# A change to a kernel

A Trainium2 kernel in Tile. Each change is traced through the code before it is run; then its result is given, and at the end why.

## The inputs

From the reference program:

~~~python
D_MODEL = 1024
BATCH = 1
SEQ = 512
DEPTH = 2
CHUNK = 64
Q_BLOCK = 128
N_MEM = 256
HEAD_DIM = 64
EPS = 1e-6
A_HEADS = D_MODEL // (2 * HEAD_DIM)
IDX_HEADS = 8
IDX_DIM = 64
TOPK_MAX = 256
B_VDIM = 2 * HEAD_DIM
B_HEADS = D_MODEL // (2 * B_VDIM)
C_HEADS = D_MODEL // HEAD_DIM
C_BAND = 9
REL_CLIP = 256
T5_BUCKETS = 32
T5_MAX_DIST = 128
T5_HEADS = A_HEADS + B_HEADS
M_HEADS = 4
M_DIM = 128
D_FF = 2816
kernel_name = 'hybrid_chunk_causal_encoder'
~~~

The reference program's inputs, by name, type and shape:

~~~text
x: float32 [1, 512, 1024]
mem: float32 [1, 256, 1024]
t5_bias: float32 [32, 12]
l0_ffn1_norm: float32 [1024]
l0_ffn1_wg: float32 [1024, 2816]
l0_ffn1_wu: float32 [1024, 2816]
l0_ffn1_wd: float32 [2816, 1024]
l0_mix_norm: float32 [1024]
l0_w_in: float32 [1024, 3656]
l0_a_q_norm: float32 [64]
l0_a_k_norm: float32 [64]
l0_idx_k_norm: float32 [64]
l0_b_q_norm: float32 [64]
l0_b_k_norm: float32 [64]
l0_b_lq1: float32 [64]
l0_b_lk1: float32 [64]
l0_b_lq2: float32 [64]
l0_b_lk2: float32 [64]
l0_b_subln: float32 [128]
l0_w_out: float32 [1024, 1024]
l0_mem_norm: float32 [1024]
l0_mem_src_norm: float32 [1024]
l0_mem_wq: float32 [1024, 512]
l0_mem_wkv: float32 [1024, 1024]
l0_mem_q_norm: float32 [128]
l0_mem_k_norm: float32 [128]
l0_mem_wo: float32 [512, 1024]
l0_ffn2_norm: float32 [1024]
l0_ffn2_wg: float32 [1024, 2816]
l0_ffn2_wu: float32 [1024, 2816]
l0_ffn2_wd: float32 [2816, 1024]
l1_ffn1_norm: float32 [1024]
l1_ffn1_wg: float32 [1024, 2816]
l1_ffn1_wu: float32 [1024, 2816]
l1_ffn1_wd: float32 [2816, 1024]
l1_mix_norm: float32 [1024]
l1_w_in: float32 [1024, 3072]
l1_c_q_norm: float32 [64]
l1_c_k_norm: float32 [64]
l1_c_rel_bias: float32 [513, 16]
l1_w_out: float32 [1024, 1024]
l1_mem_norm: float32 [1024]
l1_mem_src_norm: float32 [1024]
l1_mem_wq: float32 [1024, 512]
l1_mem_wkv: float32 [1024, 1024]
l1_mem_q_norm: float32 [128]
l1_mem_k_norm: float32 [128]
l1_mem_wo: float32 [512, 1024]
l1_ffn2_norm: float32 [1024]
l1_ffn2_wg: float32 [1024, 2816]
l1_ffn2_wu: float32 [1024, 2816]
l1_ffn2_wd: float32 [2816, 1024]
~~~

## The kernel

This version passes the check below. Parts that the changes do not touch are left out, as marked.

~~~python
import math
from contextlib import ExitStack
import numpy as np
import concourse.bass as bass
import concourse.tile as tile
from concourse import mybir
from concourse.masks import make_identity
F32 = mybir.dt.float32
F32R = mybir.dt.float32r
BF = mybir.dt.bfloat16
AF = mybir.ActivationFunctionType
OP = mybir.AluOpType
AX = mybir.AxisListType.X
PSUM = bass.MemoryType.PSUM
P = 128
S = 512
D = 1024
F = 2816
KB = D // P
FB = F // P
QB = S // P
NMEM = 256
# ... lines 23 to 30 left out
GAP_S = 600
GAP_PT = 2600
GAP_PV = 600
GAP_IDX = 2000
TOP_A = 2
# ... lines 36 to 47 stand in the diff
        c = next(gemm, "end") if live else None
        if c == "end":
            live = False
            c = None
        return c
    for gap in att:
        if gap is None:
            assert pull() is not None
        else:
            while gap > 0:
                c = pull()
# ... lines 59 to 64 stand in the diff
    def __init__(self, tc, ctx, I):
        self.tc, self.nc, self.I = tc, tc.nc, I
        nc = self.nc
        pool = lambda name, bufs, **kw: ctx.enter_context(tc.tile_pool(name=name, bufs=bufs, **kw))
        self.const = pool("const", 1)
        self.xp = pool("xp", 1)
        self.wp = pool("wp", 2)
        self.ps = pool("ps", 4, space=PSUM)
        self.small = pool("small", 2)
        self.dram = pool("dram", 1, space=bass.MemoryType.DRAM)
        self.ident = self.const.tile([P, P], F32, name="ident")
        make_identity(nc, self.ident)
        self.identb = self.const.tile([P, P], BF, name="identb")
        nc.vector.tensor_copy(self.identb, self.ident)
        self.ones = self.const.tile([P, 1], F32, name="ones")
        nc.vector.memset(self.ones, 1.0)
        self.mhalf = self.const.tile([P, 8], F32, name="mhalf")
        nc.vector.memset(self.mhalf, -0.5)
        cols = I["cols"].shape[1]
# ... lines 84 to 90 stand in the diff
        return self.cols[:, a:a + n]
    def bank(self, tag):
        return self.ps.tile([P, 512], F32, name="ps_" + tag, tag=tag)
    def bank2(self):
        self.pflip ^= 1
        return self.bank("pa" if self.pflip else "pb")
    def wload(self, src, n):
        nc = self.nc
        with self.tc.high_priority():
            w = self.wp.tile([P, 1024], F32, name="wf", tag="wf")
            nc.sync.dma_start(w[:, :n], src)
            wh = self.wp.tile([P, 1024], F32R, name="wh", tag="wh")
            nc.scalar.activation(wh[:, :n], w[:, :n], AF.Copy)
            wl = self.wp.tile([P, 1024], F32R, name="wl", tag="wl")
            self.wcount += 1
            eng = nc.gpsimd if self.wshare and self.wcount % self.wshare == 0 else nc.vector
            eng.tensor_sub(wl[:, :n], w[:, :n], wh.bitcast(F32)[:, :n])
        return wh, wl
    def xtile(self):
        return self.xp.tile([P, S], F32, name="x", tag="x", bufs=KB)
    def park_x(self):
# ... lines 112 to 124 stand in the diff
        xh = self.xp.tile([P, S], F32R, name="xh", tag="xs", bufs=2 * KB)
        nc.scalar.activation(xh, x, AF.Copy, scale=g)
        xl = self.xp.tile([P, S], F32R, name="xl", tag="xs", bufs=2 * KB)
        nc.vector.scalar_tensor_tensor(xl, x, g, xh.bitcast(F32), op0=OP.mult, op1=OP.subtract)
        return xh, xl
    def square(self, acc, x, n, pool=None):
        nc = self.nc
        if acc is None:
            acc = (pool or self.xp).tile([P, S], F32, name="acc", tag="acc", bufs=1)
            nc.scalar.activation(acc[:, :n], x, AF.Square)
        else:
            sq = self.xp.tile([P, S], F32, name="sq", tag="sq", bufs=2)
            nc.scalar.activation(sq[:, :n], x, AF.Square)
# ... lines 138 to 149 stand in the diff
    def stats(self, acc, nb):
        nc = self.nc
        p = self.bank("pb")
        for i in range(nb):
            nc.tensor.matmul(p[:, i:i + 1], acc[:, i * P:(i + 1) * P], self.ones, start=True, stop=True)
        v = self.small.tile([P, 4], F32, name="v", tag="v")
        nc.vector.tensor_scalar(v[:, :nb], p[:, :nb], 1.0 / D, EPS, op0=OP.mult, op1=OP.add)
        r = self.small.tile([P, 4], F32, name="r", tag="r")
        self.rsqrt(r[:, :nb], v[:, :nb], nb)
        return v, r
    def ffn(self, pre):
        nc, I = self.nc, self.I
# ... lines 162 to 168 stand in the diff
            def gated(pp):
                gs = tp.tile([P, S], F32, name="gs", tag="gs")
                nc.vector.tensor_mul(gs, pp[0], R)
                t = tp.tile([P, S], F32, name="t", tag="t")
                nc.scalar.activation(t, gs, AF.Tanh, scale=0.5)
                w = tp.tile([P, S], F32, name="w", tag="t")
                nc.vector.scalar_tensor_tensor(w, t, 1.0, gs, op0=OP.add, op1=OP.mult)
# ... lines 176 to 180 left out
                nc.scalar.activation(hh, h, AF.Copy)
                hl = hp.tile([P, S], F32R, name="hl", tag="H", bufs=2 * FB)
                nc.vector.tensor_sub(hl, h, hh.bitcast(F32))
                H.append((hh, hl))
# ... lines 185 to 196 stand in the diff
                    continue
                if f == 1:
                    p = self.bank2()
                    for i in range(QB):
                        nc.tensor.transpose(p[:, i * P:(i + 1) * P], r[:, i:i + 1].to_broadcast([P, P]), self.ident)
                    R = tp.tile([P, S], F32, name="R", tag="R", bufs=1)
                    nc.vector.tensor_copy(R, p)
                    gated(first)
                gated(pp)
                if f == 3 and self.mem_r is None:
                    self.mem_stats()
            for d in range(KB):
                p = self.bank2()
                n = 0
                for c, nb in ((0, 8), (8, 8), (16, 6)):
                    wh, wl = self.wload(I[pre + "wd"][d, :, c * P:(c + nb) * P], nb * P)
                    for j in range(nb):
                        for a, b in ((wh, 0), (wl, 0), (wh, 1)):
                            nc.tensor.matmul(p, a[:, j * P:(j + 1) * P], H[c + j][b], start=n == 0, stop=n == 3 * FB - 1)
# ... lines 216 to 251 stand in the diff
        deep = 1024 // width
        banks += [self.bank("pa") for _ in range(QB // per)]
        for kp in range(KB // deep):
            wh, wl = self.wload(src[kp], 1024)
            for i in range(QB):
                o = (i % per) * width
                for kk in range(deep):
                    k = deep * kp + kk
                    for a, b in ((0, wh), (0, wl), (1, wh)):
                        nc.tensor.matmul(banks[i // per][:, o:o + width], xs[k][a][:, i * P:(i + 1) * P],
                                         b[:, kk * width:(kk + 1) * width],
                                         start=(k == 0 and a == 0 and b is wh and o == 0),
                                         stop=(k == KB - 1 and a == 1 and i % per == per - 1))
                yield 1300
    def head_norm(self, t, epsv, dh, mp):
        nc = self.nc
        h = 512 // dh
        sq = self.xp.tile([P, S], F32, name="sq", tag="sq", bufs=2)
        nc.scalar.activation(sq, t, AF.Square)
        ss = self.small.tile([P, 8], F32, name="ss", tag="ss", bufs=4)
        nc.vector.tensor_reduce(ss[:, :h], sq.rearrange("p (h d) -> p h d", d=dh), axis=AX, op=OP.add)
        n = h // len(epsv)
        for c, e in enumerate(epsv):
            nc.vector.tensor_scalar(ss[:, c * n:(c + 1) * n], ss[:, c * n:(c + 1) * n], 1.0 / dh, e, op0=OP.mult, op1=OP.add)
        f = self.small.tile([P, 8], F32, name="f", tag="f", bufs=4)
        self.rsqrt(f[:, :h], ss[:, :h], h)
        t3 = t.rearrange("p (h d) -> p h d", d=dh)
        nc.gpsimd.tensor_mul(t3, t3, f[:, :h].unsqueeze(2).to_broadcast([P, h, dh]))
    def raw(self, banks, mp):
        out = []
        with self.tc.high_priority():
            for b in banks:
                t = mp.tile([P, S], F32, name="qk", tag="qk", bufs=self.qkbufs)
                self.nc.scalar.copy(t, b)
                out.append(t)
        return out
    def heads(self, banks, v, mp):
        out = self.raw(banks, mp)
        with self.tc.high_priority():
            for i, t in enumerate(out):
                self.head_norm(t, [v[:, i:i + 1]], 64, mp)
        return out
    def values(self, banks, r, dh, mp):
        nc, out = self.nc, []
        with self.tc.high_priority():
            for i, b in enumerate(banks):
                t = mp.tile([P, 1024], F32R, name="vp", tag="vp", bufs=self.vbufs)
                t3 = t.rearrange("p (h d) -> p h d", d=2 * dh)
                p3 = b.rearrange("p (h d) -> p h d", d=dh)
                nc.scalar.activation(t3[:, :, :dh], p3, AF.Copy, scale=r[:, i:i + 1])
                nc.vector.scalar_tensor_tensor(t3[:, :, dh:], p3, r[:, i:i + 1], t3.bitcast(F32)[:, :, :dh],
                                               op0=OP.mult, op1=OP.subtract)
                out.append(t)
        return out
    def var_rstd(self, acc):
        v, r = self.stats(acc, QB)
        e = self.small.tile([P, 4], F32, name="epsv", tag="epsv")
        self.nc.vector.tensor_scalar(e, v, EPS, None, op0=OP.mult)
        return e, r
# ... lines 311 to 321 left out
    def make_k(self, kn, o, gcol):
# ... lines 323 to 326 left out
        for z in (0, 1):
            mine, other = slice(z * 64, z * 64 + 64), slice(64 - z * 64, 128 - z * 64)
            kh, kl = self.kz[z]
# ... lines 330 to 334 left out
    def logits(self, q, k, z, masks=None, blocks=range(QB)):
        nc = self.nc
        out, shared = {}, None
        for i in blocks:
            n = max(256, (i + 1) * P)
            if i < 2:
                if shared is None:
                    shared = self.bank("pb")
                bank, o = shared, i * 256
            else:
                bank, o = self.bank("pb"), 0
# ... lines 346 to 353 left out
    def softmax_exp(self, lg, bias, mp):
        nc = self.nc
        m = self.small.tile([P, 4], F32, name="m", tag="m", bufs=4)
        rs = self.small.tile([P, 4], F32, name="rs", tag="rs", bufs=4)
        es = []
        for i in range(QB):
            n = (i + 1) * P
            bank, o = lg[i]
# ... lines 362 to 379 left out
        b = mp.tile([P, S], F32, name="bias", tag="bias", bufs=2)
# ... lines 381 to 383 left out
    def attend64(self, qk, vp, vbase, base, gcol, biasname, o_tiles, mp, masks=None):
# ... lines 385 to 407 left out
        for j in (0, 1):
# ... lines 409 to 414 left out
            for z in (0, 1):
                h = 2 * (base + j) + z
                bias = self.bias_tile(biasname, h, mp)
                es, rs = self.softmax_exp(self.logits(q, k, z, masks), bias, mp)
# ... lines 419 to 428 left out
    def done(self, o):
        self.outs.append(o)
    def attend_diff(self, qk, vp, base, gcol, biasname, o_tiles, nlam, subln, mp):
        nc = self.nc
        def finish(e, es0, h, o):
# ... lines 434 to 445 left out
            sq = self.xp.tile([P, S], F32, name="osq", tag="sq", bufs=2)
# ... lines 447 to 462 left out
        for j in (0, 1):
# ... lines 464 to 467 left out
            last = self.unfinished()
# ... lines 469 to 472 left out
            bias = self.bias_tile(biasname, 8 + h, mp)
            e0, s0 = self.softmax_exp(self.logits(q, k, 0), bias, mp)
            next(last, None)
            yield GAP_S
            e1, s1 = self.softmax_exp(self.logits(q, k, 1), bias, mp)
# ... lines 478 to 490 left out
    def index_scores(self, sc, iq, ikt, coef, mp):
# ... lines 492 to 494 left out
        for j in range(4):
            q = self.make_q(iq, j * P)
            yield GAP_QK
            for z in (0, 1):
                h = 2 * j + z
                lg = self.logits(q, ikt, z, blocks=range(1, QB))
                for i in range(1, QB):
                    n = (i + 1) * P
                    bank, o = lg[i]
# ... lines 504 to 516 left out
        for _ in range(16):
# ... lines 518 to 527 left out
    def index_gemm(self, banks, xs):
        nc = self.nc
        wh, wl = self.wload(self.I["l0_w_ikw"], 1024)
# ... lines 531 to 537 left out
    def index_keys(self, out, p, epsv, r, mp):
        nc = self.nc
        raw = self.xp.tile([72, S], F32, name="ikraw", tag="sq", bufs=2)
# ... lines 541 to 548 left out
        sq = self.xp.tile([P, QB * 64], F32, name="iksq", tag="sq", bufs=2)
# ... lines 550 to 552 left out
        nc.vector.tensor_reduce(ss, s3, axis=AX, op=OP.add)
# ... lines 554 to 570 left out
        kh = mp.tile([P, S], F32R, name="ikh", tag="ikh", bufs=1)
        nc.scalar.activation(kh, p, AF.Copy, scale=g)
        kl = mp.tile([P, S], F32R, name="ikl", tag="ikl", bufs=1)
        nc.vector.scalar_tensor_tensor(kl, p, g, kh.bitcast(F32), op0=OP.mult, op1=OP.subtract)
# ... lines 575 to 579 left out
        self.nc.vector.scalar_tensor_tensor(g, self.col(q), scale, self.col(k), op0=OP.mult, op1=OP.mult)
# ... lines 581 to 594 left out
    def mem_kv(self, pre, mp):
        nc = self.nc
        gain = self.col(pre + "mem_src_norm")
        banks = [[self.bank("pa") for _ in range(2)] for _ in range(2)]
        tiles = []
        for k in range(KB):
            wh, wl = self.wload(self.I[pre + "mem_wkv"][k], 1024)
            m = mp.tile([P, NMEM], F32, name="mem", tag="mem", bufs=2)
            nc.sync.dma_start(m, self.I["memT"][k * P:(k + 1) * P, :])
            g = gain[:, k:k + 1]
            mh = mp.tile([P, NMEM], F32R, name="mh", tag="mh", bufs=2)
            nc.scalar.activation(mh, m, AF.Copy, scale=g)
            ml = mp.tile([P, NMEM], F32R, name="ml", tag="ml", bufs=2)
            nc.vector.scalar_tensor_tensor(ml, m, g, mh.bitcast(F32), op0=OP.mult, op1=OP.subtract)
            for i in range(2):
                for c in range(2):
                    for n, (a, b) in enumerate(((mh, wh), (mh, wl), (ml, wh))):
                        nc.tensor.matmul(banks[c][i], a[:, i * P:(i + 1) * P], b[:, c * 512:(c + 1) * 512],
                                         start=(k == 0 and n == 0), stop=(k == KB - 1 and n == 2))
                yield 1300
        kn, vp = [], []
        for i in range(2):
            t = mp.tile([P, S], F32, name="qk", tag="qk", bufs=self.qkbufs)
            nc.scalar.copy(t, banks[0][i])
            kn.append(t)
            t = mp.tile([P, 1024], F32R, name="vp", tag="vp", bufs=self.vbufs)
            t3 = t.rearrange("p (h d) -> p h d", d=256)
            p3 = banks[1][i].rearrange("p (h d) -> p h d", d=P)
            r = self.mem_r[:, i:i + 1]
            nc.scalar.activation(t3[:, :, :P], p3, AF.Copy, scale=r)
            nc.vector.scalar_tensor_tensor(t3[:, :, P:], p3, r, t3.bitcast(F32)[:, :, :P], op0=OP.mult, op1=OP.subtract)
            vp.append(t)
        for i in range(2):
            self.head_norm(kn[i], [self.mem_epsv[:, i:i + 1]], P, mp)
        self.memkv = (kn, vp)
    def mem_keys(self, pre, mp):
        nc = self.nc
        kn, vp = self.memkv
        gcol = self.gain_col(pre + "mem_q_norm", pre + "mem_k_norm", float(P) ** -0.5)
        kh = mp.tile([P, 4 * NMEM], F32R, name="mkh", tag="vp", bufs=self.vbufs)
        kl = mp.tile([P, 4 * NMEM], F32R, name="mkl", tag="vp", bufs=self.vbufs)
        for hp in range(2):
            p = self.bank("pb")
            for hh in range(2):
                for i in range(2):
                    h = 2 * hp + hh
                    nc.tensor.transpose(p[:, hh * 256 + i * P:hh * 256 + (i + 1) * P], kn[i][:, h * P:(h + 1) * P], self.ident)
            sl = slice(hp * 512, hp * 512 + 512)
            nc.scalar.activation(kh[:, sl], p, AF.Copy, scale=gcol)
            nc.vector.scalar_tensor_tensor(kl[:, sl], p, gcol, kh.bitcast(F32)[:, sl], op0=OP.mult, op1=OP.subtract)
        return kh, kl, vp
    def mem_stats(self):
        nc = self.nc
        with ExitStack() as ctx:
            mp = ctx.enter_context(self.tc.tile_pool(name="ms", bufs=2))
            acc = None
            for k in range(KB):
                m = mp.tile([P, NMEM], F32, name="mem", tag="mem", bufs=4)
                nc.sync.dma_start(m, self.I["memT"][k * P:(k + 1) * P, :])
                acc = self.square(acc, m, NMEM, mp)
            v, r = self.stats(acc, 2)
            self.mem_r = self.const.tile([P, 2], F32, name="mem_r")
            nc.vector.tensor_copy(self.mem_r, r[:, 0:2])
            self.mem_epsv = self.const.tile([P, 2], F32, name="mem_epsv")
            nc.vector.tensor_scalar(self.mem_epsv, v[:, 0:2], EPS, None, op0=OP.mult)
# ... lines 660 to 678 stand in the diff
            kcol = slice(h * NMEM, (h + 1) * NMEM)
            for ip in range(2):
                p = self.bank("pb")
                for ii in range(2):
                    i = 2 * ip + ii
# ... lines 684 to 696 stand in the diff
            for i in range(QB):
                sl = es[i // 2][:, (i % 2) * 256:(i % 2) * 256 + 256]
                nc.vector.tensor_scalar(sl, sl, rc[:, i:i + 1], None, op0=OP.mult)
            return es
        def turn(es):
            for j in range(2):
                p = self.bank("pb")
                for i in range(QB):
                    o = (i % 2) * 256 + j * P
                    nc.tensor.transpose(p[:, i * P:(i + 1) * P], es[i // 2][:, o:o + P], self.ident)
                nc.scalar.copy(self.pz[2 * j][0], p)
                nc.vector.tensor_sub(self.pz[2 * j][1], p, self.pz[2 * j][0].bitcast(F32))
        def values(h, vp):
            p = self.bank("pb")
            c = 0
            for j in range(2):
                a, b = self.pz[2 * j]
                vh = vp[j][:, 2 * h * P:(2 * h + 1) * P]
                vl = vp[j][:, (2 * h + 1) * P:(2 * h + 2) * P]
                for s, t in ((vh, a), (vl, a), (vh, b)):
                    nc.tensor.matmul(p, s, t, start=c == 0, stop=c == 5)
                    c += 1
            oh = self.xp.tile([P, S], F32R, name="oh", tag="xs", bufs=2 * KB)
            nc.scalar.copy(oh, p)
            ol = self.xp.tile([P, S], F32R, name="ol", tag="xs", bufs=2 * KB)
# ... lines 722 to 759 stand in the diff
        pair = lambda n, w: tuple(mp.tile([P, w], F32R, name=n + c, tag=n + c, bufs=1) for c in "hl")
        self.wshare = WSHARE
        self.qz = [mp.tile([P, S], F32R, name="qz%d" % z, tag="qz%d" % z, bufs=1) for z in (0, 1)]
        self.kz = [pair("kz%d" % z, S) for z in (0, 1)]
# ... lines 764 to 767 left out
            nc.gpsimd.memset(t[:, 0:P].bitcast(F32), 0.0)
        self.outs = []
        self.pend = None
        return mp
# ... lines 772 to 778 stand in the diff
                oh = self.xp.tile([P, S], F32R, name="oh", tag="xs", bufs=2 * KB)
                nc.scalar.copy(oh, o)
                ol = self.xp.tile([P, S], F32R, name="ol", tag="xs", bufs=2 * KB)
# ... lines 782 to 794 stand in the diff
    def mixer0(self):
        pre, I = "l0_", self.I
        with ExitStack() as ctx:
            self.qkbufs, self.vbufs, self.ebufs = 12, 8, 2
            mp = self.open_mixer(ctx, pre)
            xs, acc = self.xs, self.acc
            os = self.park_x()
            w = I[pre + "w_in"]
            nlam = self.lam()
            ga = self.gain_col(pre + "a_q_norm", pre + "a_k_norm", 64 ** -0.5)
            gb = self.gain_col(pre + "b_q_norm", pre + "b_k_norm", 64 ** -0.5)
            sub = self.small.tile([P, 1], F32, name="subg", tag="gcol", bufs=6)
            self.nc.vector.tensor_scalar(sub, self.col(pre + "b_subln"), 1.0 - LAMBDA_INIT, None, op0=OP.mult)
            ready = []
            def gemm():
                b = []
                yield from self.gemm_nat(b, w[0], xs)
                iq = self.raw(b, mp)
                b = []
                yield from self.index_gemm(b, xs)
                v, r = self.var_rstd(acc)
                ready.append((iq, b[0], v, r))
                b = []
                self.wshare = WS[0]
                yield from self.gemm_nat(b, w[1], xs)
                bqk = self.heads(b, v, mp)
                b = []
                self.wshare = WS[1]
                yield from self.gemm_nat(b, w[2], xs)
                bv = self.values(b, r, P, mp)
                ready.append((bqk, bv))
                b = []
                self.wshare = WS[2]
                yield from self.gemm_nat(b, w[3], xs)
                bqk = self.heads(b, v, mp)
                ready.append((bqk, bv))
                b = []
                self.wshare = WS[3]
                yield from self.gemm_nat(b, w[4], xs)
                aqk = self.heads(b, v, mp)
                b = []
                self.wshare = WS[4]
                yield from self.gemm_nat(b, w[5], xs)
                av = self.values(b, r, 64, mp)
                ready.append((aqk, av))
                b = []
                yield from self.gemm_nat(b, w[6], xs)
# ... lines 842 to 848 stand in the diff
                iq, p, v, r = ready[0]
                yield from self.index_keys(ik, p, v, r, mp)
                yield from self.index_scores(sc, iq, *ik, mp)
                yield from self.wait(ready, 1)
# ... lines 853 to 871 stand in the diff
        with ExitStack() as ctx:
            self.qkbufs, self.vbufs, self.ebufs = 12, 8, 2
            mp = self.open_mixer(ctx, pre)
            xs, acc = self.xs, self.acc
            os = self.park_x()
            w = I[pre + "w_in"]
            g = self.gain_col(pre + "c_q_norm", pre + "c_k_norm", 64 ** -0.5)
            ready = []
            def gemm():
                v = None
                for half in (0, 1):
                    b = []
                    yield from self.gemm_nat(b, w[3 * half], xs)
                    if v is None:
                        v, r = self.var_rstd(acc)
                    qk = self.heads(b, v, mp)
                    b = []
                    yield from self.gemm_nat(b, w[3 * half + 1], xs)
                    vv = self.values(b, r, 64, mp)
                    ready.append((qk, vv))
                    b = []
                    yield from self.gemm_nat(b, w[3 * half + 2], xs)
                    qk = self.heads(b, v, mp)
                    ready.append((qk, vv))
                yield from self.mem_kv(pre, mp)
                yield from self.mix_out(I[pre + "w_out"], list(range(KB)), os, mp)
            def att():
                for n in range(4):
                    yield from self.wait(ready, n)
                    if n == 0:
# ... lines 902 to 908 stand in the diff
        self.load_x()
        for layer in (0, 1):
            self.ffn("l%d_ffn1_" % layer)
            (self.mixer0, self.mixer1)[layer]()
            self.ffn("l%d_ffn2_" % layer)
        for d in range(KB):
            self.nc.sync.dma_start(out[d * P:(d + 1) * P, :], self.x[d])
COLS = {}
def _layout(inp):
    a = {k: np.asarray(v) for k, v in inp.items()}
    out = {}
    def blocks(w):
        k, n = w.shape
        return np.ascontiguousarray(w.reshape(k // P, P, n // P, P).transpose(2, 1, 0, 3).reshape(n // P, P, k))
    def wide(parts):
        w = np.stack(parts)
        c = w.shape[0]
        return np.ascontiguousarray(w.reshape(c, KB // 2, 2, P, 512).transpose(0, 1, 3, 2, 4).reshape(c, KB // 2, P, 1024))
    out["xT"] = np.ascontiguousarray(a["x"][0].T)
    out["memT"] = np.ascontiguousarray(a["mem"][0].T)
    cols, n = [], 0
    def col(name, v):
        nonlocal n
        COLS[name] = (n, v.shape[1])
        n += v.shape[1]
        cols.append(v)
    for l in (0, 1):
        pre = "l%d_" % l
        for f in ("ffn1_", "ffn2_"):
            col(pre + f + "norm", a[pre + f + "norm"].reshape(KB, P).T)
            out[pre + f + "wg"] = blocks(a[pre + f + "wg"])
            out[pre + f + "wu"] = blocks(a[pre + f + "wu"])
            out[pre + f + "wd"] = blocks(a[pre + f + "wd"])
        for g in ("mix_norm", "mem_norm", "mem_src_norm"):
            col(pre + g, a[pre + g].reshape(KB, P).T)
        for g in ("mem_q_norm", "mem_k_norm"):
# ... lines 945 to 952 stand in the diff
            if pre + key == "l0_w_out":
                m = np.concatenate([m[512:], m[:512]])
            kp = m.shape[0] // 256
            out[pre + key] = np.ascontiguousarray(
                m.reshape(kp, 2, P, 2, 4, P).transpose(3, 0, 2, 1, 4, 5).reshape(2, kp, P, 1024))
    col("l0_b_subln", a["l0_b_subln"].reshape(1, P).T)
    out["cols"] = np.ascontiguousarray(np.concatenate(cols, axis=1))
    w = a["l0_w_in"]
    chunk = lambda parts: np.concatenate([w[:, o:o + n] for o, n in parts], axis=1)
    out["l0_w_in"] = wide([chunk(c) for c in L0_CHUNKS])
    ikw = np.zeros((D, P), w.dtype)
    ikw[:, :72] = w[:, 2048:2120]
    out["l0_w_ikw"] = blocks(ikw)[0]
    w = a["l1_w_in"]
    out["l1_w_in"] = wide([chunk(c) for c in L1_CHUNKS])
    lqk = np.concatenate([a["l0_b_lq1"], a["l0_b_lk1"], a["l0_b_lq2"], a["l0_b_lk2"]])
    out["lqk"] = np.ascontiguousarray(np.broadcast_to(lqk, (P, 256)))
    rel = 384 + np.arange(P)[:, None] - np.arange(S)[None, :]
    dist = np.abs(rel)
    bucket = np.where(dist < 8, dist, 8 + np.searchsorted(np.array([12, 16, 23, 32, 46, 64, 91]), dist, side="right"))
    bucket = bucket + 16 * (rel < 0)
    out["bias0"] = np.ascontiguousarray(a["t5_bias"][bucket].transpose(2, 0, 1))
    b1 = a["l1_c_rel_bias"][np.clip(rel, -256, 256) + 256].transpose(2, 0, 1)
    out["bias1"] = np.ascontiguousarray(b1)
    return out
def kernel(**inputs):
    import concourse.bacc as bacc
    from concourse.bass_utils import run_bass_kernel_spmd
    arrays = _layout(inputs)
    nc = bacc.Bacc("TRN2", target_bir_lowering=False, num_devices=1)
    I = {k: nc.dram_tensor(k, v.shape, mybir.dt.from_np(v.dtype), kind="ExternalInput").ap() for k, v in arrays.items()}
    out = nc.dram_tensor("yT", (D, S), F32, kind="ExternalOutput").ap()
    with tile.TileContext(nc, schedule_with_timeline_sim=True) as tc:
        with ExitStack() as ctx:
            ctx.enter_context(tc.manual_schedule(engines={mybir.EngineType.PE}))
            Encoder(tc, ctx, I).run(out)
    res = run_bass_kernel_spmd(nc, [arrays], core_ids=[0])
    return np.ascontiguousarray(res.results[0]["yT"].T)[None]
~~~

## The check

Each version is built for the chip and then run in the instruction-level simulator with its race detector on. The run must end, and the outputs must be finite and agree with the reference within bounds. A version can fail by a data race, a semaphore race, a deadlock, NaN or inf, wrong values, a read of memory that it has not written, or a refusal by the build. The simulator fills memory that was never written with NaN and refuses most reads of bytes that still belong to an earlier tile. Tile gives a tile its slot at its first write; tiles of one tag take their slots in the order in which the code first writes them, while other ready work may be reordered; a deadlock over slots is found when the kernel is built. The race detector takes semaphore waits and drains, with what follows from them, as order. Queue order serves between TensorE's matmuls and transposes, except in the row-tile case below; on another engine it does not order a compute instruction's write after an earlier compute instruction's read, whatever the distance. It also counts as data races, when nothing orders them, two engines on one PSUM bank and 32-partition quadrant, reads included; two matmuls from different row tiles of one tiling mode into one bank and quadrant; and two Pool instructions in which different Q7 cores both read or both write the same 16 partitions, the cores being counted from each operand's start partition. A wait on an engine's compute instruction covers its earlier compute instructions. Most reads of SBUF or PSUM bytes last written under another tensor's name are refused, padding included.

## Change 1, to the kernel above

~~~diff
--- before.py
+++ after.py
@@ -36,12 +36,15 @@
 TOP_B = 2
 WS = (2, 2, 2, 2, 2, 2, 2, 2)
 GAP_NORM = 3900
+X_Q = 1500
+X_S = 2000
+X_T = 1200
 LAMBDA_INIT = 0.8 - 0.6 * math.exp(0.0)
 L0_CHUNKS = [[(1536, 512)], [(2120, 256), (2632, 256)], [(3144, 512)], [(2376, 256), (2888, 256)],
              [(0, 256), (512, 256)], [(1024, 512)], [(256, 256), (768, 256)]]
 L1_CHUNKS = [[(0, 256), (1024, 256)], [(2048, 512)], [(256, 256), (1280, 256)],
              [(512, 256), (1536, 256)], [(2560, 512)], [(768, 256), (1792, 256)]]
-def weave(gemm, att):
+def weave(gemm, att, over):
     live = True
     def pull():
         nonlocal live
@@ -59,6 +62,7 @@
                 if c is None:
                     break
                 gap -= c
+    over()
     for _ in gemm:
         pass
 class Encoder:
@@ -84,7 +88,8 @@
         self.cols = self.const.tile([P, cols], F32, name="cols")
         nc.sync.dma_start(self.cols, I["cols"])
         self.pflip = self.wcount = self.wshare = 0
-        self.x = []
+        self.x = [None] * KB
+        self.left = 0
         self.mem_r = None
     def col(self, name):
         a, n = COLS[name]
@@ -112,13 +117,13 @@
         self.parked = self.dram.tile([KB, P, S], F32, name="parked", tag="parked", bufs=2)
         for d in range(KB):
             self.nc.sync.dma_start(self.parked[d], self.x[d])
-        self.x = None
+        self.x = [None] * KB
         return [self.xtile() for _ in range(KB)]
     def load_x(self):
         for d in range(KB):
             t = self.xtile()
             self.nc.sync.dma_start(t, self.I["xT"][d * P:(d + 1) * P, :])
-            self.x.append(t)
+            self.x[d] = t
             self.made(d, t)
     def split(self, x, g):
         nc = self.nc
@@ -138,12 +143,14 @@
             nc.gpsimd.tensor_add(acc[:, :n], acc[:, :n], sq[:, :n])
         return acc
     def made(self, k, x):
-        if k == 0:
-            self.xs, self.acc = [], None
+        if self.left == 0:
+            self.xs, self.order, self.acc, self.left = [None] * KB, [], None, KB
             self.norm = self.norms.pop(0) if self.norms else None
+        self.left -= 1
         if self.norm is None:
             return
-        self.xs.append(self.split(x, self.col(self.norm)[:, k:k + 1]))
+        self.order.append(k)
+        self.xs[k] = self.split(x, self.col(self.norm)[:, k:k + 1])
         self.acc = self.square(self.acc, x, S)
     def rsqrt(self, out, v, n):
         self.nc.gpsimd.tensor_tensor(out, v, self.mhalf[:, :n], op=OP.pow)
@@ -162,7 +169,7 @@
         with ExitStack() as ctx:
             hp = ctx.enter_context(self.tc.tile_pool(name=pre + "h", bufs=1))
             tp = ctx.enter_context(self.tc.tile_pool(name=pre + "t", bufs=2))
-            xs, acc = self.xs, self.acc
+            xs, order, acc = self.xs, self.order, self.acc
             self.wshare = 0
             R = None
             H = []
@@ -185,12 +192,12 @@
             for f in range(FB):
                 ws = [self.wload(src[f], 1024) for src in (I[pre + "wg"], I[pre + "wu"])]
                 pp = [self.bank2(), self.bank2()]
-                for ks in ((range(KB - 1), [KB - 1]) if f == 0 else (range(KB),)):
+                for ks in ((order[:KB // 2], order[KB // 2:KB - 1], order[KB - 1:]) if f == 0 else (order,)):
                     for (wh, wl), p in zip(ws, pp):
-                        for k in ks:
-                            for a, b in ((wh, 0), (wl, 0), (wh, 1)):
+                        for a, b in ((wh, 0), (wh, 1), (wl, 0)):
+                            for k in ks:
                                 nc.tensor.matmul(p, a[:, k * P:(k + 1) * P], xs[k][b],
-                                                 start=k == 0 and a is wh and b == 0, stop=k == KB - 1 and b == 1)
+                                                 start=k == order[0] and a is wh and b == 0, stop=k == order[-1] and a is wl)
                 if f == 0:
                     v, r = self.stats(acc, QB)
                     first = pp
@@ -216,36 +223,55 @@
                             n += 1
                 nc.vector.scalar_tensor_tensor(self.x[d], p, 0.25, self.x[d], op0=OP.mult, op1=OP.add)
                 self.made(d, self.x[d])
-    def out_proj(self, src, nk, parts, mp=None):
-        nc = self.nc
-        for g in range(2):
-            banks = None
-            for kp in range(nk // 2):
-                while parts(2 * kp) is None or parts(2 * kp + 1) is None:
-                    yield None
-                if banks is None:
-                    banks = [self.bank("pa") for _ in range(4)]
-                wh, wl = self.wload(src[g, kp], 1024)
-                for dd in range(4):
-                    for kk in range(2):
-                        k = 2 * kp + kk
-                        o = (kk * 4 + dd) * P
-                        for a, b in ((wh, 0), (wl, 0), (wh, 1)):
-                            nc.tensor.matmul(banks[dd], a[:, o:o + P], parts(k)[b],
-                                             start=k == 0 and a is wh and b == 0, stop=k == nk - 1 and b == 1)
+    def out_proj(self, src, nk, parts, fill, mp=None):
+        nc = self.nc
+        half = nk // 2
+        w = {}
+        def step(g, k, banks, first, last):
+            while parts(k) is None:
+                yield None
+            if not banks:
+                banks += [self.bank("pa") for _ in range(4)]
+            if (g, k // 2) not in w:
+                w[g, k // 2] = self.wload(src[g, k // 2], 1024)
+            wh, wl = w[g, k // 2]
+            for dd in range(4):
+                o = ((k % 2) * 4 + dd) * P
+                for a, b in ((wh, 0), (wh, 1), (wl, 0)):
+                    nc.tensor.matmul(banks[dd], a[:, o:o + P], parts(k)[b],
+                                     start=k == first and a is wh and b == 0, stop=k == last and a is wl)
+                if dd % 2:
                     yield 1300
+        def add(g, banks, fresh, done):
             for dd in range(4):
                 d = 4 * g + dd
-                if mp is None:
-                    t = self.x[d]
-                    nc.vector.tensor_add(t, banks[dd], t)
-                else:
+                if fresh and mp is not None:
                     old = mp.tile([P, S], F32, name="xr", tag="xr", bufs=2)
                     nc.sync.dma_start(old, self.parked[d])
-                    t = self.xtile()
-                    nc.vector.tensor_add(t, banks[dd], old)
-                    self.x.append(t)
-                self.made(d, t)
+                    self.x[d] = self.xtile()
+                    nc.vector.tensor_add(self.x[d], banks[dd], old)
+                else:
+                    nc.vector.tensor_add(self.x[d], banks[dd], self.x[d])
+                if done:
+                    self.made(d, self.x[d])
+        b0 = []
+        for k in range(half):
+            yield from step(0, k, b0, 0, half - 1)
+        add(0, b0, True, False)
+        b1 = []
+        for k in range(nk - 1):
+            yield from step(1, k, b1, 0, nk - 1)
+        while self.attending:
+            yield None
+        b0 = [self.bank("pb") for _ in range(4)]
+        for k in fill:
+            yield from step(0, k, b0, half, nk - 1)
+        yield from step(1, nk - 1, b1, 0, nk - 1)
+        add(1, b1, True, True)
+        for k in range(half, nk):
+            if k not in fill:
+                yield from step(0, k, b0, half, nk - 1)
+        add(0, b0, False, True)
     def gemm_nat(self, banks, src, xs, width=512):
         nc = self.nc
         per = 512 // width
@@ -660,19 +686,25 @@
     def xattn(self, pre, mp):
         nc, I = self.nc, self.I
         xs, acc = self.xs, self.acc
+        order = self.order
         parts = []
         ready = []
-        def query(h, qn):
-            p = self.bank("pb")
-            for i in range(QB):
-                o = (i % 2) * 256 + (h % 2) * P
-                nc.tensor.transpose(p[:, i * P:(i + 1) * P], qn[i // 2][:, o:o + P], self.ident)
+        def query(p):
             qh = mp.tile([P, S], F32R, name="xqh", tag="qk", bufs=self.qkbufs)
             nc.scalar.copy(qh, p)
             ql = mp.tile([P, S], F32R, name="xql", tag="qk", bufs=self.qkbufs)
             nc.vector.tensor_sub(ql, p, qh.bitcast(F32))
-            return qh, ql
-        def soft(h, qh, ql, kh, kl):
+            sq = self.xp.tile([P, S], F32, name="sq", tag="sq", bufs=2)
+            nc.scalar.activation(sq, p, AF.Square)
+            return qh, ql, sq
+        def soft(h, qh, ql, sq, kh, kl, epsv):
+            ps = self.bank("pb")
+            for i in range(QB):
+                nc.tensor.matmul(ps[:, i:i + 1], sq[:, i * P:(i + 1) * P], self.ones, start=True, stop=True)
+            v = self.small.tile([P, 4], F32, name="xv", tag="xv", bufs=2)
+            nc.vector.scalar_tensor_tensor(v, ps[:, 0:QB], 1.0 / P, epsv, op0=OP.mult, op1=OP.add)
+            f = self.small.tile([P, 4], F32, name="xf", tag="f", bufs=4)
+            self.rsqrt(f, v, QB)
             m = self.small.tile([P, 4], F32, name="xm", tag="m", bufs=4)
             rs = self.small.tile([P, 4], F32, name="xrs", tag="rs", bufs=4)
             es = []
@@ -684,13 +716,14 @@
                     sl = slice(i * P, (i + 1) * P)
                     for n, (a, b) in enumerate(((qh, kh), (ql, kh), (qh, kl))):
                         nc.tensor.matmul(p[:, ii * 256:(ii + 1) * 256], a[:, sl], b[:, kcol], start=n == 0, stop=n == 2)
-                nc.vector.tensor_reduce(m[:, 2 * ip:2 * ip + 2], p.rearrange("p (i c) -> p i c", c=256), axis=AX, op=OP.max,
-                                        negate=True)
+                mi = m[:, 2 * ip:2 * ip + 2]
+                nc.vector.tensor_reduce(mi, p.rearrange("p (i c) -> p i c", c=256), axis=AX, op=OP.max, negate=True)
+                nc.vector.tensor_mul(mi, mi, f[:, 2 * ip:2 * ip + 2])
                 e = mp.tile([P, S], F32, name="xe", tag="qk", bufs=self.qkbufs)
                 for ii in range(2):
                     i = 2 * ip + ii
                     nc.scalar.activation(e[:, ii * 256:(ii + 1) * 256], p[:, ii * 256:(ii + 1) * 256], AF.Exp,
-                                         bias=m[:, i:i + 1], accum_out=rs[:, i:i + 1])
+                                         bias=m[:, i:i + 1], scale=f[:, i:i + 1], accum_out=rs[:, i:i + 1])
                 es.append(e)
             rc = self.small.tile([P, 4], F32, name="xrc", tag="rc", bufs=4)
             nc.vector.reciprocal(rc, rs)
@@ -722,38 +755,54 @@
             nc.vector.tensor_sub(ol, p, oh.bitcast(F32))
             parts.append((oh, ol))
         def gemm():
-            v = None
-            for half in (0, 1):
-                banks = []
-                yield from self.gemm_nat(banks, I[pre + "mem_wq"][half], xs, 256)
-                qn = self.raw(banks, mp)
-                if v is None:
-                    v, _ = self.var_rstd(acc)
-                for c, t in enumerate(qn):
-                    self.head_norm(t, [v[:, 2 * c:2 * c + 1], v[:, 2 * c + 1:2 * c + 2]], P, mp)
-                ready.append(qn)
-            yield from self.out_proj(I[pre + "mem_wo"], 4, lambda k: parts[k] if k < len(parts) else None)
+            for h0 in (0, 2):
+                ws, banks = [], []
+                for h in (h0, h0 + 1):
+                    ws.append(self.wload(I[pre + "mem_wq"][h], 1024))
+                    banks.append(self.bank("pa"))
+                for ks in ((order[:KB // 2], order[KB // 2:KB - 1], order[KB - 1:]) if h0 == 0 else (order,)):
+                    for (wh, wl), p in zip(ws, banks):
+                        for k in ks:
+                            for a, b in ((wh, 0), (wh, 1), (wl, 0)):
+                                nc.tensor.matmul(p, a[:, k * P:(k + 1) * P], xs[k][b],
+                                                 start=k == order[0] and a is wh and b == 0, stop=k == order[-1] and a is wl)
+                            if k % 2:
+                                yield 1300
+                        if ks[-1] == order[-1]:
+                            ready.append(p)
+                if h0 == 0:
+                    epsv.append(self.var_rstd(acc)[0])
+            yield from self.out_proj(I[pre + "mem_wo"], 4, lambda k: parts[k] if k < len(parts) else None, (2,))
+        epsv = []
         def att():
             kh, kl, vp = self.mem_keys(pre, mp)
-            for half in (0, 1):
-                while len(ready) <= half:
+            qs, es = {}, {}
+            def first(h):
+                yield from self.wait(ready, h)
+                qs[h] = query(ready[h])
+                yield X_Q
+                while not epsv:
                     yield None
-                if half == 0:
-                    yield 6500
-                h0, h1 = 2 * half, 2 * half + 1
-                q0 = query(h0, ready[half])
-                q1 = query(h1, ready[half])
-                yield 2500
-                e0 = soft(h0, *q0, kh, kl)
-                e1 = soft(h1, *q1, kh, kl)
-                yield 2500
-                turn(e0)
-                yield 2000
-                values(h0, vp)
-                turn(e1)
-                yield 2000
-                values(h1, vp)
-        weave(gemm(), att())
+                es[h] = soft(h, *qs[h], kh, kl, epsv[0])
+            def second(h):
+                turn(es[h])
+                yield X_T
+                values(h, vp)
+            yield from first(0)
+            yield X_S
+            yield from first(1)
+            yield X_S
+            yield from second(0)
+            yield from first(2)
+            yield X_S
+            yield from second(1)
+            yield X_S
+            yield from first(3)
+            yield X_S
+            yield from second(2)
+            yield X_S
+            yield from second(3)
+        self.weave(gemm(), att())
     def open_mixer(self, ctx, pre):
         nc = self.nc
         mp = ctx.enter_context(self.tc.tile_pool(name=pre + "m", bufs=2))
@@ -772,7 +821,6 @@
     def mix_out(self, src, order, os, mp):
         nc = self.nc
         got = {}
-        self.x = []
         def parts(k):
             o = os[order[k]]
             if k not in got and any(o is t for t in self.outs):
@@ -782,13 +830,18 @@
                 nc.vector.tensor_sub(ol, o, oh.bitcast(F32))
                 got[k] = (oh, ol)
             return got.get(k)
-        return self.out_proj(src, KB, parts, mp)
+        return self.out_proj(src, KB, parts, (4, 5), mp)
     def along(self, gen, other, n):
         for c in gen:
             with self.tc.issue_after(self.mark.ins):
                 for _ in range(n):
                     next(other, None)
             yield c
+    def weave(self, gemm, att):
+        def over():
+            self.attending = False
+        self.attending = True
+        weave(gemm, att, over)
     def wait(self, ready, n):
         while len(ready) <= n:
             yield None
@@ -842,7 +895,7 @@
                 aqk = self.heads(b, v, mp)
                 ready.append((aqk, av))
                 yield from self.mem_kv(pre, mp)
-                yield from self.mix_out(I[pre + "w_out"], list(range(4, 8)) + list(range(4)), os, mp)
+                yield from self.mix_out(I[pre + "w_out"], list(range(KB)), os, mp)
             def att():
                 sc, ik = {}, []
                 yield from self.wait(ready, 0)
@@ -853,19 +906,19 @@
                 yield GAP_NORM
                 masks = {}
                 top = self.index_top(masks, sc, mp)
-                yield from self.along(self.attend_diff(*ready[1], 0, gb, "bias0", os[4:6], nlam, sub, mp), top, TOP_A)
+                yield from self.along(self.attend_diff(*ready[1], 0, gb, "bias0", os[0:2], nlam, sub, mp), top, TOP_A)
                 yield from self.wait(ready, 2)
                 yield GAP_NORM
-                yield from self.along(self.attend_diff(*ready[2], 2, gb, "bias0", os[6:8], nlam, sub, mp), top, TOP_B)
+                yield from self.along(self.attend_diff(*ready[2], 2, gb, "bias0", os[2:4], nlam, sub, mp), top, TOP_B)
                 yield from self.along(self.close_diff(), top, TOP_B)
                 for _ in top:
                     pass
                 yield from self.wait(ready, 3)
-                yield from self.attend64(*ready[3], 0, 0, ga, "bias0", os[0:2], mp, masks)
+                yield from self.attend64(*ready[3], 0, 0, ga, "bias0", os[4:6], mp, masks)
                 yield from self.wait(ready, 4)
-                yield from self.attend64(*ready[4], 0, 2, ga, "bias0", os[2:4], mp, masks)
+                yield from self.attend64(*ready[4], 0, 2, ga, "bias0", os[6:8], mp, masks)
                 yield from self.unfinished()
-            weave(gemm(), att())
+            self.weave(gemm(), att())
             self.xattn(pre, mp)
     def mixer1(self):
         pre, I = "l1_", self.I
@@ -902,7 +955,7 @@
                         yield GAP_NORM
                     yield from self.attend64(*ready[n], 8 * (n // 2), 2 * n, g, "bias1", os[2 * n:2 * n + 2], mp)
                 yield from self.unfinished()
-            weave(gemm(), att())
+            self.weave(gemm(), att())
             self.xattn(pre, mp)
     def run(self, out):
         self.norms = ["l%d_%s_norm" % (l, n) for l in (0, 1) for n in ("ffn1", "mix", "mem", "ffn2")]
@@ -945,8 +998,7 @@
             col(pre + g, a[pre + g].reshape(1, P).T)
         for g in ("a_q_norm", "a_k_norm", "idx_k_norm", "b_q_norm", "b_k_norm") if l == 0 else ("c_q_norm", "c_k_norm"):
             col(pre + g, np.tile(a[pre + g], 2).reshape(1, P).T)
-        wq = a[pre + "mem_wq"].reshape(2, 4, P, 2, 256)
-        out[pre + "mem_wq"] = np.ascontiguousarray(wq.transpose(3, 0, 2, 1, 4).reshape(2, 2, P, 1024))
+        out[pre + "mem_wq"] = blocks(a[pre + "mem_wq"])
         out[pre + "mem_wkv"] = np.ascontiguousarray(a[pre + "mem_wkv"].reshape(KB, P, 1024))
         for key in ("w_out", "mem_wo"):
             m = a[pre + key]
~~~

### Trace

**Step 1. Hunks in order.**
- `X_Q`, `X_S`, `X_T`: gap constants.
- `weave`/`over`: clears `self.attending` when `att` ends.
- `self.x`, `park_x`, `load_x`, `made`: blocks indexed by `k`; `self.order` records arrival.
- `ffn`: matmuls follow `order`, new loop nest and flags.
- `out_proj`: new schedule; a weight cache `w` over tags `wh`/`wl` (pool `wp`, 2 slots); banks `pa` ×4 twice, `pb` ×4; tags `x`, `xr`.
- `query`/`soft`: q read straight from a `pa` bank; new `sq`, `xv`, `xf` (tag `f`), `scale=f`.
- xattn `gemm`/`att`: per-head projection, `fill=(2,)`.
- `mix_out`: `fill=(4, 5)`; `mixer0` reorders `os`; `mem_wq` layout becomes `blocks`.

**Step 2. `made` and `order`.** `load_x` and the `ffn` down loop give order 0..7. `out_proj` calls `add(1, b1, True, True)` then `add(0, b0, False, True)`, giving 4,5,6,7,0,1,2,3. `left` runs 8 to 0 in each round. `ffn` and xattn use `order`, and `xs[k]` is indexed by block, so weight column `k*P` meets the right block.

**Step 3. `ffn` flags.** For f = 0 the `ks` groups are order[:4], order[4:7], order[7:]. `start` needs `k == order[0]`, `wh`, `b == 0`: the first matmul on `p`. `stop` needs `k == order[-1]` and `wl`: the last one. Each `p` is its own bank, so one group per bank.

**Step 4. Weight cache in `mix_out`, nk = 8, half = 4.** `wload` draws `wh` and `wl` from `pool("wp", 2)`, so at most two pairs are live. The sequence of loads and last uses:
- g = 0, k = 0..3: W(0,0), W(0,1), dead after k = 3.
- g = 1, k = 0..6 (`range(nk - 1)`): W(1,0), W(1,1), W(1,2), then W(1,3) at k = 6. W(1,3) is read again at k = 7 and keeps its slot.
- `fill` k = 4, 5: W(0,2) in the other slot, which W(1,2) has freed. It is dead after k = 5.
- `step(1, 7, ...)` reuses W(1,3).
- g = 0, k = 6, 7: W(0,3) takes the slot of W(0,2).

Is a third pair ever needed while two are held? The peak is W(1,3) plus W(0,2), which is two. Slots come from a free pool, so W(0,3) need not wait on a fixed rotation.

**Step 5. The same for xattn, nk = 4, half = 2, fill (2,).** W(0,0) serves k = 0, 1. W(1,0) serves k = 0, 1, and W(1,1) is loaded at k = 2 and held for k = 3. The fill k = 2 loads W(0,1), held for k = 3. `step(1, 3)` and `step(0, 3)` load nothing. Peak two again. The next `ffn` `wload` waits only on those matmuls, which precede its own on TensorE.

**Step 6. Accumulation flags in `step`.** `start=k == first and a is wh and b == 0`: first b0 at k = 0, b1 at k = 0, second b0 at `half` (4 in fill (4,5), 2 in fill (2,)), each the first step issued on those banks. `stop` falls on `wl` at `last`. Each `dd` has its own bank, and every k of 0..nk-1 is visited once per g. Column `o = ((k % 2) * 4 + dd) * P` matches the old `(kk * 4 + dd) * P`.

**Step 7. PSUM slots.** b1 needs the four `pa` slots held by the first b0; `add(0, b0, True, False)` reads and frees them. The second b0 takes all four `pb` slots only after `while self.attending`, when every `att` bank is already traced. Does any step after `over()` yield on a missing part and leave something unfinished? `for _ in gemm` would spin if `parts(k)` stayed None, but `att` has ended with `unfinished()` or `second(3)`, so all parts exist. The next `bank("pb")` in `mem_keys` or `ffn` is traced after both `add` calls.

**Step 8. Tag `x` (8 slots) in the mixers.** `os` fills all eight. `add(0, b0, True, False)` allocates four `xtile()`; `os[0..3]` were last read by `parts(0..3)` when split into `oh`/`ol`, so those slots come free. `mix_out` now uses `range(KB)` and `att` finishes `os[0:2]`, `os[2:4]` first. `add(1, ...)` follows `parts(4..7)`. Values: the layout puts `m[512:]` (the B heads) first in `l0_w_out`, and `attend_diff` now writes `os[0:4]`; before, order 4..7 named the same outputs. The mapping holds. `add(0, b0, False, True)` updates `self.x[d]` in place on VectorE under Tile's tracking.

**Step 9. Tag `xs` (16 slots).** In a mixer, the `got` pairs for k = 0..7 take 16 slots once the old `xs` die. `add(1, b1, True, True)` splits four blocks, 8 tiles. At that point got[0..5] are dead (k = 4, 5 finished in fill), 12 slots free; got[6], got[7] remain. The final `add` has all 16 minus 8. In xattn, `values(0)` allocates `oh` while all 16 `xs` are live. Does it precede their last readers? `att` runs first(0), first(1), second(0). After `ready[1]` is appended, `gemm` enters h0 = 2. The last readers of every `xs[k]` are head 3's matmuls. Head 2 yields 4 times, head 3 4 times. Pulls available: `X_Q` 1500 gives 2, `X_S` 2000 gives 2, first(1) 2, `X_S` 2, `X_T` 1200 gives 1.

**Step 10. Counting those pulls.** In the h0 = 0 last group, k = order[7] = 3 is odd: head 0 yields, the next pull appends `ready[0]` and stops at head 1's yield. first(0)'s `X_Q`: pull 1 appends `ready[1]` and `epsv`, reaches head 2 yield 1 (k = 5); pull 2 yield 2. `X_S`: yields 3, 4. first(1) `X_Q`: head 3 yields 1, 2. `X_S`: yields 3, 4, so head 3's last matmul (k = 3) is traced. `values(0)` comes later. The `oh` write waits on matmuls that sit earlier on TensorE, so no cycle forms.

**Step 11. `pa` in xattn.** Four head banks fill four slots. The `X_T` pull appends `ready[3]` and yields None on `parts(0)`. After `values(0)`, first(2) runs `query(ready[2])`; its `X_Q` pull starts `step(0, 0)`, writing four new `pa` banks, dd 0..3 in two pulls. Heads 0, 1, 2 are queried, giving three slots. The fourth belongs to head 3, whose `query` is traced later, in first(3).

**Step 12. Does that close a cycle?** The dd = 3 matmul blocks TensorE until `query(ready[3])` has run on ScalarE and VectorE. Only PE is under `manual_schedule`; other ready work may be reordered. But `query` writes tags `qk` and `sq`, and tiles of one tag are first written in code order. `soft(2)` is traced before first(3) and writes `xe` with tag `qk`; that Exp needs `soft(2)`'s logits matmuls, traced after the dd = 3 matmul of the `X_Q` pulls. The chain: dd = 3 matmul needs a `pa` slot, which needs `xqh`/`xql` of head 3, which follow `xe` of head 2, which needs PE matmuls queued behind dd = 3. Both pulls happen: 1500 − 1300 = 200 > 0, so the second pull traces dd 2, 3. `parts(0)` exists since `values(0)` appended it. The loop is closed on itself.

**Step 13. Remaining places.** `exp(f·p + f·(−max))` with f > 0 is a correct softmax; `ss/P + epsv` matches `head_norm`. `sq` covers 128 partitions, and `ps[:, 0:QB]` is fully written. Operands are legal: one PSUM input each, fp32 pointer scalars.

**Step 14. Forecast.** Flags, layouts and weight slots check out. The `pa` slot cycle of step 12 follows from fixed PE order and same-tag write order, so the build is expected to report a deadlock. It fails to occur only if the builder relaxes PE order for a blocked matmul.

Verdict before the run: it deadlocks (chance of passing: 17 in 100).

### Result

The version deadlocked.

~~~text
DeadlockException: Deadlock detected!
Tile wh_6416 (needed by I-6417, InstActivation from kernel.py::108) is waiting for a slot of tag 'wh' (without tag= or offset=, a tile's tag is its name) of pool 'wp' (bufs=2); all of that tag's slots are held by wh_6210, wh_6320.
Tile wf_6573 (needed by I-6574, InstDMACopy from kernel.py::106) is waiting for a slot of tag 'wf' (without tag= or offset=, a tile's tag is its name) of pool 'wp' (bufs=2); all of that tag's slots are held by wf_6414, wf_6461.
Tile ps_pa_6207 (needed by I-6223, InstMatmult from kernel.py::241) is waiting for a slot of tag 'pa' of pool 'ps' (bufs=4); all of that tag's slots are held by ps_pa_6036, ps_pa_6204, ps_pa_6205, ps_pa_6206.
If the tiles on a line above must be live at the same time, raise bufs= for their tag or give some of them another tag.
  line 1037, in kernel: with tile.TileContext(nc, schedule_with_timeline_sim=True) as tc:
~~~

## Trying a fix

Step 12 found it: ps_pa_6207 is the dd = 3 bank, 6204 to 6206 are dd 0 to 2, and 6036 is head 3's unread bank. The wh and wf waits follow. The cure holds out_proj until all four queries are traced.

~~~diff
--- before.py
+++ after.py
@@ -773,9 +773,11 @@
                 if h0 == 0:
                     epsv.append(self.var_rstd(acc)[0])
+            while len(qs) < 4:
+                yield None
             yield from self.out_proj(I[pre + "mem_wo"], 4, lambda k: parts[k] if k < len(parts) else None, (2,))
-        epsv = []
+        epsv, qs = [], {}
         def att():
             kh, kl, vp = self.mem_keys(pre, mp)
-            qs, es = {}, {}
+            es = {}
             def first(h):
                 yield from self.wait(ready, h)
~~~

The four output banks are now drawn in first(3)'s X_Q pulls, after query(ready[3]), whose qk and sq slots depend only on earlier matmuls. The X_T pull still appends ready[3] before the new None, so the assertion in weave holds. Weight pairs still peak at two. The remaining risk is a later fault in the reordered second mixer, its pb banks or its x slots, which the deadlock may have hidden. Chance of passing: 82 in 100.

The patched version passed the check.

The run confirms that tracing all four queries before `out_proj` lets the build order everything; the patched version was not run on a chip. The fault is cured. Given up is filling the gaps from `first(2)` to the start of `first(3)` with output-projection matmuls. The try's "reordered second mixer" fits only the new `out_proj` that `mixer1` gets; the change reorders `os` in `mixer0` alone. The printed mixers copy their `gemm_nat` and `mem_kv` banks in `gemm`. The index bank `b[0]` is instead handed to `index_keys` in `att`, on lines partly left out; that hand-over is as it was before the change, and the patched version passes with it.

## Why change 1 failed

The deciding rule is the check's: tiles of one tag are first written in the order in which the code writes them. It puts head 3's `query` behind `soft(2)`, while `manual_schedule` keeps `soft(2)`'s matmuls behind the blocked one.

Before the change, `qn = self.raw(banks, mp)` traced each pair's copies in `gemm`, ahead of `out_proj`, so no output bank waited on an interleaved reader.

On a chip. The build stops while the instructions are being ordered, so no program exists and nothing reaches a chip.

The trace in hindsight. Step 12 decided it, on the pull counts of steps 10 and 11, which hold. The result settles the doubt of step 14: the builder did not move later matmuls past the blocked one. The `wh` and `wf` waits do not refute steps 4 and 5, since the patched version keeps the weight cache with two slots. Steps 7 and 8 rested in part on left-out lines (`unfinished`, the attention bodies), and step 4's free-pool remark on builder behaviour; the patched version passes with those parts unchanged.

To carry over. When a PSUM bank's evacuation moves from the producing generator to an interleaved consumer under fixed PE order, count the pulls to see whether a new bank of that tag is written before the old one's reader is traced. Then check whether that reader must follow, by tag order or by a data dependence, work that needs later matmuls.
